# A change to a kernel

A Trainium2 kernel in raw Bass. Each change is traced through the code before it is run; then its result is given, and at the end why.

## The inputs

From the reference program:

~~~python
D_MODEL = 1024
BATCH = 1
SEQ = 128
DEPTH = 2
DEC_BATCH = 1
DEC_SEQ = 512
PAST_LEN = 128
GRID_W = 64
EPS = 1e-6
ROPE_THETA = 10000.0
ROPE_DIM = 32
Q_BLOCK = 128
F32 = jnp.float32
H_A = 4
DK_A = ROPE_DIM
DV_A = 2 * DK_A
W_A = H_A * DV_A
H_B = 8
NOPE_B = 64
ROPE_B = ROPE_DIM
DV_B = 64
W_B = H_B * DV_B
Q_RANK_B = 256
KV_RANK_B = 128
H_C = 4
DK_C = 64
DV_C = 64
W_QK_C = H_C * DK_C
W_C = H_C * DV_C
CONV_C = 3
CHUNK_C = 64
MIX_W = W_A + W_B + W_C
A_Q = 0
A_K = A_Q + H_A * 2 * DK_A
A_V = A_K + H_A * 2 * DK_A
B_QC = A_V + W_A
B_KVC = B_QC + Q_RANK_B
B_KR = B_KVC + KV_RANK_B
C_QKV = B_KR + ROPE_B
C_G = C_QKV + 2 * W_QK_C + W_C
C_BF = C_G + W_C
C_BB = C_BF + H_C
C_AF = C_BB + H_C
C_AB = C_AF + H_C
P_IN = C_AB + H_C
PEER_HEADS = 8
N_KEYS = 128
N_EXPERTS = N_KEYS * N_KEYS
PEER_TOPK = 16
PEER_DQ = 256
PEER_BLOCK = 128
kernel_name = 'hybrid_diffusion_prefix_step'
~~~

The reference program's inputs, by name, type and shape:

~~~text
x_prompt: float32 [1, 128, 1024]
x_sample: float32 [1, 512, 1024]
cache_a_k: float32 [1, 2, 128, 4, 2, 32]
cache_a_v: float32 [1, 2, 128, 4, 64]
cache_b_ckv: float32 [1, 2, 128, 128]
cache_b_krope: float32 [1, 2, 128, 32]
state_c_fwd: float32 [1, 2, 4, 64, 64]
state_c_bwd: float32 [1, 2, 4, 64, 64]
c: float32 [1, 1024]
c_ctx: float32 [1024]
w_mod: float32 [2, 1024, 6144]
b_mod: float32 [2, 6144]
g_norm1: float32 [2, 1024]
w_in: float32 [2, 1024, 2224]
lam_q1: float32 [2, 32]
lam_k1: float32 [2, 32]
lam_q2: float32 [2, 32]
lam_k2: float32 [2, 32]
g_subln: float32 [2, 64]
g_qc: float32 [2, 256]
w_uq: float32 [2, 256, 768]
g_kvc: float32 [2, 128]
w_ukv: float32 [2, 128, 1024]
conv_c: float32 [2, 3, 768]
a_log_f: float32 [2, 4]
a_log_b: float32 [2, 4]
dt_bias_f: float32 [2, 4]
dt_bias_b: float32 [2, 4]
g_onorm: float32 [2, 64]
w_out: float32 [2, 1024, 1024]
g_norm2: float32 [2, 1024]
w_pq: float32 [2, 1024, 2048]
peer_keys: float32 [2, 8, 2, 128, 128]
peer_u: float32 [2, 16384, 1024]
peer_v: float32 [2, 16384, 1024]
g_final: float32 [1024]
~~~

## The kernel

This version passes the check below. Parts that the changes do not touch are left out, as marked.

~~~python
import math
from contextlib import ExitStack
import numpy as np
import concourse.bass as bass
from concourse import mybir
F32 = mybir.dt.float32
U32 = mybir.dt.uint32
ALU = mybir.AluOpType
ACT = mybir.ActivationFunctionType
AX = mybir.AxisListType
P = 128
D, L = 1024, 2
KT = D // P
# ... lines 14 to 19 left out
WCH = 512
EARLY = 4
LATE = 8
LATE_STEPS = 2 * KT
# ... lines 24 to 32 left out
KS_LEVEL = 2
AHEAD = 2
SLOTS = NH * TOPK
ITEMS = NT * NH
ROWS = ITEMS * TOPK
C = 4
UNITS = C * NT
UNIT = 2 * TOPK
MARKS = 18
UR = VR = 8
LAG = 4
WR = 4
SUBS = 6
R_SUB, R_QC, R_KVC, R_ON, R_LAM, R_ALOG, R_DT, R_LI, R_OFF, R_END = 0, 64, 320, 448, 512, 640, 648, 656, 658, 659
V_BMOD, V_G1, V_G2, V_CONV, V_END = 0, 48, 56, 64, 82
NEG = -3.0e38
def kcol(t):
    return 0 if t == 0 else P * (t + 1)
class Chain:
    def __init__(self, eng, sem):
        self.eng, self.sem, self.n = eng, sem, 0
    def mark(self, ins):
        self.n += 1
        ins.then_inc(self.sem, 1)
        return self.n
    def wait(self, n):
        self.eng.wait_ge(self.sem, n)
    def link(self, ins):
        self.wait(self.mark(ins))
class Prog:
    def __init__(self, nc, dram):
        self.nc, self.d = nc, dram
        self.sems = {}
        self.idle = []
    def sem(self, name):
        if name not in self.sems:
            self.sems[name] = self.idle.pop() if self.idle else self.nc.alloc_semaphore(name)
        return self.sems[name]
    def names_of(self, stage, *args):
# ... lines 72 to 79 stand in the diff
    shape[axis] = n
    return a.to_broadcast(shape)
def start(p):
    nc, d, sem = p.nc, p.d, p.sem
    with nc.Block() as block:
        @block.sync
        def _(sp):
            sp.dma_start(p.cons[:, :], d["consts"]).then_inc(sem("load_const"), 16)
            sp.dma_start(p.rope[:, :, :, :], d["rope"]).then_inc(sem("load_const"), 16)
            sp.dma_start(p.sc[:, :, :], d["cond"]).then_inc(sem("load_cond"), 16)
            sp.dma_start(p.x[:, 0, :], d["xp"]).then_inc(sem("load_const"), 16)
            sp.dma_start(p.x[:, 1:NT, :], d["xs"]).then_inc(sem("load_const"), 16)
            sp.wait_ge(sem("load_const"), 64)
        @block.scalar
        def _(act):
            act.wait_ge(sem("load_cond"), 16)
            nc.scalar.activation(p.sc[:, :, :], p.sc[:, :, :], ACT.Silu).then_inc(sem("silu_c"), 1)
            act.wait_ge(sem("silu_c"), 1)
def mod_and_project(p, lay):
    nc, d, sem = p.nc, p.d, p.sem
    ps = p.ps
    wsem = [sem(f"load_w{i}") for i in range(3)]
    first_fm = EARLY
    tm_order = (2, 0, 1)
    first_tm = EARLY + len(FM_CHUNKS)
    w_late = p.wlate
    sums_late = p.qkv[:, 0:4, :].rearrange("p t n -> p (t n)").rearrange("p (b g n) -> p b g n", b=3, g=2)
    jobs = []
# ... lines 108 to 123 left out
    with nc.Block() as block:
        @block.sync
        def _(sp):
            sp.dma_start(p.vec[:, :], d["vecs"][bass.ds(lay, 1)].rearrange("a p n -> p (a n)")).then_inc(sem("load_vec"), 16)
            sp.dma_start(p.row[:, :], d["rows"][bass.ds(lay, 1)].to_broadcast([P, R_END])).then_inc(sem("load_row"), 16)
# ... lines 129 to 131 left out
            for c in order:
                if c == "late":
                    for half in range(2):
                        if i >= 1:
                            sp.wait_ge(sem("late_sum"), LATE_STEPS * (i - 1) + KT * (half + 1))
                        if half == 0:
                            sp.wait_ge(sem("bias_zero"), 1)
                            sp.dma_start(p.bias[0:1, i % 2, :], d["b_late"][bass.ds(lay, 1), i]).then_inc(sem(f"load_bias{i % 2}"), 16)
                        a = (EARLY + i) * WCH
                        sp.dma_start(w_late[:, 4 * half:4 * half + 4, :],
                                     d["w_mod"][bass.ds(lay, 1), :, 4 * half:4 * half + 4, a:a + WCH].rearrange("a p k n -> p (a k) n")
# ... lines 143 to 149 left out
                if c < EARLY:
                    src = d["w_mod"][bass.ds(lay, 1), :, :, c * WCH:(c + 1) * WCH]
                    w = WCH
                elif c >= first_tm:
                    a, b = TM_CHUNKS[tm_order[c - first_tm]]
                    src = d["w_in_tm"][bass.ds(lay, 1), :, :, a:b]
                    w = b - a
                else:
                    a, b = FM_CHUNKS[c - first_fm]
                    src = d["w_in_fm"][bass.ds(lay, 1), :, :, a:b]
                    w = b - a
                sp.dma_start(w_of(c)[:, :, 0:w], src.rearrange("a p k n -> p (a k) n")).then_inc(wsem[c % 3], 16)
        @block.scalar
        def _(act):
            for t in range(NT):
                if t >= 1:
                    act.wait_ge(sem("square1"), t)
                nc.scalar.activation(p.junk[:, :], p.x[:, t, :], ACT.Square,
                                     accum_out=p.ss1[:, t:t + 1]).then_inc(sem("square1"), 1)
            act.wait_ge(sem("square1"), NT)
            nc.scalar.activation(p.rt1[:, 0:NT], p.ss1[:, 0:NT], ACT.Sqrt, bias=p.eps[:, 0:1],
                                 scale=1.0 / D).then_inc(sem("root1"), 1)
            for t in range(NT):
                act.wait_ge(sem("turned1"), t + 1)
                for q in range(2):
                    nc.scalar.activation(p.hT[:, 4 * q:4 * q + 4, t * P:(t + 1) * P],
                                         ps[1 + 2 * (t % 2) + q].rearrange("p (k n) -> p k n", k=4), ACT.Copy).then_inc(sem("xn_out"), 1)
            for j, (kind, c, i, a, b) in enumerate(jobs):
                act.wait_ge(sem("proj"), j + 1)
                if kind == "late" and i >= 1 and a == 0:
                    act.wait_ge(sem("row_store"), 16 * i)
                dst, src = proj_evac(p, j, kind, i, a, b)
                nc.scalar.activation(dst, src, ACT.Copy).then_inc(sem("proj_out"), 1)
                if kind == "late" and a == 1:
                    act.wait_ge(sem("proj_out"), j + 1)
                    nc.scalar.dma_start(d["mid_rows"][i // 2:i // 2 + 1, :, WCH * (i % 2):WCH * (i % 2) + WCH],
                                        p.mrow[0:1, :, :]).then_inc(sem("row_store"), 16)
            act.wait_ge(sem("row_store"), 16 * LATE)
        @block.vector
        def _(dve):
# ... lines 190 to 213 left out
            for g, cols in enumerate((slice(0, P), slice(P, TOK))):
                for k in range(KT):
# ... lines 216 to 218 left out
            for i in range(LATE):
                if i >= 3:
                    dve.wait_ge(sem("proj"), late_until[i - 3])
                for k in range(KT):
# ... lines 223 to 236 left out
        @block.tensor
        def _(pe):
            for t in range(NT):
# ... lines 240 to 242 left out
                for k in range(KT):
# ... lines 244 to 246 left out
            for c in range(EARLY + 1):
                if c < EARLY:
# ... lines 249 to 251 left out
                    for k in range(KT):
                        last = nc.tensor.matmul(ps[5 + c % 2][0:2, :], p.sc[:, k, :], w_of(c)[:, k, :],
                                                start=(k == 0), stop=(k == KT - 1))
# ... lines 255 to 263 left out
            for j, (kind, c, i, a, b) in enumerate(jobs):
# ... lines 265 to 269 left out
                if j < 2:
                    pe.wait_ge(sem("h_ready"), KT * (j + 1))
# ... lines 272 to 277 left out
                for k in range(KT):
                    if kind == "tm":
                        last = nc.tensor.matmul(bank[:, 0:b - a], p.hT[:, k, i * P:(i + 1) * P],
                                                w_of(c)[:, k, 0:b - a], start=(k == 0), stop=(k == KT - 1))
                    else:
                        lo, hi = (0, P) if i == 0 else (P, TOK)
                        last = nc.tensor.matmul(bank[:, 0:hi - lo], w_of(c)[:, k, b * P:(b + 1) * P],
                                                p.hT[:, k, lo:hi], start=(k == 0), stop=(k == KT - 1))
# ... lines 286 to 298 left out
def tm_product(p, pe, j, bank):
# ... lines 300 to 302 left out
    for k in range(KT):
        mm = p.nc.tensor.matmul(bank, p.hT[:, k, t * P:(t + 1) * P], p.wtm[:, c, k, :], start=(k == 0), stop=(k == KT - 1))
# ... lines 305 to 310 left out
def conv(p):
    nc, sem, ps = p.nc, p.sem, p.ps
    with nc.Block() as block:
        @block.vector
        def _(dve):
            own = Chain(dve, sem("dve_conv"))
            for pair in range(3):
                for tap in range(3):
                    for b in (2 * pair, 2 * pair + 1):
                        w = p.vec[:, V_CONV + 3 * b + tap:V_CONV + 3 * b + tap + 1]
                        x = p.qkvT[:, b, tap:tap + LINE - 2]
                        if tap == 0:
                            n = own.mark(nc.vector.tensor_scalar(p.convd[:, b, :], x, w, None, ALU.mult))
                        else:
                            own.wait(6 * pair + 2 * tap - 1 + b % 2)
                            n = own.mark(nc.vector.scalar_tensor_tensor(
                                out=p.convd[:, b, :], in0=x, scalar=w, in1=p.convd[:, b, :],
                                op0=ALU.mult, op1=ALU.add))
        @block.scalar
        def _(act):
            for b in range(6):
                act.wait_ge(sem("dve_conv"), 6 * (b // 2) + 5 + b % 2)
                nc.scalar.activation(p.convd[:, b, :], p.convd[:, b, :], ACT.Silu).then_inc(sem("conv_silu"), 1)
            nc.scalar.activation(p.proj[:, :, GATE:BF], p.proj[:, :, GATE:BF], ACT.Silu).then_inc(sem("gate_silu"), 1)
            act.wait_ge(sem("gate_silu"), 1)
            for j in range(CONV_JOBS):
                tm_copy(p, act, j, ps[5 + j])
            for t in range(NT):
                for h, (a, b) in enumerate(((0, 512), (512, 768))):
                    act.wait_ge(sem("conv_turned"), 2 * t + h + 1)
                    nc.scalar.activation(p.qkv[:, t, a:b], ps[(2 * t + h) % 8][:, 0:b - a],
                                         ACT.Copy).then_inc(sem("qkv_out"), 1)
        @block.tensor
        def _(pe):
            for j in range(CONV_JOBS):
                tm_product(p, pe, j, ps[5 + j])
            for t in range(NT):
                lo = 0 if t == 0 else 130 + P * (t - 1)
                for h, (a, b) in enumerate(((0, 4), (4, 6))):
                    j = 2 * t + h
                    pe.wait_ge(sem("conv_silu"), b)
                    if j >= 8:
                        pe.wait_ge(sem("qkv_out"), j - 7)
                    if j == 5:
                        pe.wait_ge(sem("tm_out"), CONV_JOBS)
                    for k in range(a, b):
                        last = nc.tensor.transpose(ps[j % 8][:, (k - a) * P:(k - a + 1) * P],
                                                   p.convd[:, k, lo:lo + P], p.ident)
                    last.then_inc(sem("conv_turned"), 1)
def delta(p, lay):
    nc, sem, ps = p.nc, p.sem, p.ps
# ... lines 362 to 368 left out
    with nc.Block() as block:
        @block.sync
        def _(sp):
            sp.wait_ge(sem("states_zero"), 1)
            sp.wait_ge(sem("step0"), 1)
            sp.wait_ge(sem("step1"), 1)
            for d, name in enumerate(("sf", "sb")):
                sp.dma_start(p.d["out_" + name][bass.ds(lay, 1)].rearrange("l h d v -> d (l h) v"),
                             p.state[:, d, :, :]).then_inc(sem("store"), 16)
            sp.wait_ge(sem("store"), 32)
            for d, name in enumerate(("sf", "sb")):
                sp.dma_start(p.state[:, d, :, :],
                             p.d["in_" + name][bass.ds(lay, 1)].rearrange("l h d v -> d (l h) v")).then_inc(sem("load_state"), 16)
        @block.gpsimd
        def _(pool):
            nc.gpsimd.memset(p.state[:, :, :, :], 0.0).then_inc(sem("states_zero"), 1)
            for s in range(NT):
                for lvl in range(1, LEVELS):
                    for d in range(2):
                        pool.wait_ge(sem(f"lt_ready{d}"), s + 1)
                        n = doubling(s, lvl)
                        if n >= 2:
                            pool.wait_ge(sem(f"t1{d}"), n - 1)
                        nc.gpsimd.tensor_tensor(p.mlt[:, d, lvl_buf(n), :, :], p.lt[:, d, :, :],
                                                bc(p.lmask[:, d, lvl, :], 1, HC), ALU.mult).then_inc(sem(f"mlt{d}"), 1)
        @block.scalar
        def _(act):
# ... lines 396 to 440 left out
        @block.vector
        def _(dve):
# ... lines 443 to 470 left out
            for s in range(NT):
                for d in range(2):
                    t, c = tile_of(s, d), 4 * d
                    dve.wait_ge(sem(f"rows{d}"), s + 1)
# ... lines 475 to 521 left out
                for d in range(2):
                    t, c = tile_of(s, d), 4 * d
                    dve.wait_ge(sem(f"w{d}"), s + 1)
                    nc.vector.tensor_tensor(p.w[:, d, :, :], heads(ps[4 * d + 1][:, 0:256]),
                                            bc(p.bet[:, t, c:c + 4], 2, 64), ALU.mult).then_inc(sem(f"w_out{d}"), 1)
# ... lines 527 to 537 left out
        @block.tensor
        def _(pe):
# ... lines 540 to 553 left out
            for s in range(NT):
                for d in range(2):
# ... lines 556 to 567 left out
                    mm.then_inc(sem(f"rows{d}"), 1)
# ... lines 569 to 629 left out
                for d in range(2):
                    B = ps[4 * d:4 * d + 4]
                    pe.wait_ge(sem(f"w_out{d}"), s + 1)
# ... lines 633 to 677 left out
    nc, sem = p.nc, p.sem
# ... lines 679 to 691 left out
def prepare_attention(p, lay):
    nc, d, sem, ps = p.nc, p.d, p.sem, p.ps
# ... lines 694 to 712 left out
    with nc.Block() as block:
        @block.sync
        def _(sp):
            one = bass.ds(lay, 1)
            sp.dma_start(p.cak[:, :], d["cache_a_k"][one].rearrange("l p n -> p (l n)")).then_inc(sem("load_cache"), 16)
            sp.dma_start(p.cav[:, :], d["cache_a_v"][one].rearrange("l p n -> p (l n)")).then_inc(sem("load_cache"), 16)
            sp.dma_start(p.cckv[:, :], d["cache_ckv"][one].rearrange("l p n -> p (l n)")).then_inc(sem("load_cache"), 16)
            sp.dma_start(p.ckr[:, 64:96], d["cache_kr"][one].rearrange("l p n -> p (l n)")).then_inc(sem("load_cache"), 16)
            sp.dma_start(p.wuq[:, :, :], d["w_uq"][one].rearrange("l p k n -> p (l k) n")).then_inc(sem("load_wuq"), 16)
            sp.dma_start(p.wukn[:, :], d["w_ukn"][one].rearrange("l p n -> p (l n)")).then_inc(sem("load_wuk"), 16)
            sp.dma_start(p.wukv[:, :], d["w_ukv"][one].rearrange("l p n -> p (l n)")).then_inc(sem("load_wuk"), 16)
            sp.dma_start(d["out_ak"][one].rearrange("l p n -> p (l n)"), p.proj[:, 0, KA:VA]).then_inc(sem("store_ctx"), 16)
            sp.dma_start(d["out_av"][one].rearrange("l p n -> p (l n)"), p.proj[:, 0, VA:QC]).then_inc(sem("store_ctx"), 16)
            sp.wait_ge(sem("normed"), 1)
            sp.dma_start(d["out_ckv"][one].rearrange("l p n -> p (l n)"), p.proj[:, 0, KVC:KR]).then_inc(sem("store_ctx"), 16)
            sp.dma_start(d["out_kr"][one].rearrange("l p n -> p (l n)"), p.proj[:, 0, KR:GATE]).then_inc(sem("store_ctx"), 16)
            sp.wait_ge(sem("store_ctx"), 64)
            for name in p.delta_sems:
                sp.sem_clear(sem(name))
        @block.gpsimd
        def _(pool):
            nc.gpsimd.memset(p.krp[:, :, 0:64], 0.0).then_inc(sem("pads"), 1)
            nc.gpsimd.memset(p.ckr[:, 0:64], 0.0).then_inc(sem("pads"), 1)
        @block.scalar
        def _(act):
# ... lines 738 to 764 left out
        @block.vector
        def _(dve):
            own = Chain(dve, sem("dve_prep"))
            low_norm(p, dve, own)
            delta_out(p, dve, own)
            for i in range(2):
                q1 = R_LAM + 64 * i
                nc.vector.tensor_tensor_reduce(out=p.junk[:, 512 + 32 * i:544 + 32 * i], in0=p.row[:, q1:q1 + 32], in1=p.row[:, q1 + 32:q1 + 64],
                                               scale=1.0, scalar=0.0, op0=ALU.mult, op1=ALU.add,
                                               accum_out=p.lam[:, i:i + 1]).then_inc(sem("lam_dot"), 1)
            for j, (kind, t, half) in enumerate(jobs):
                if not on_vector[j]:
                    continue
                dve.wait_ge(sem("p_mm"), j + 1)
                b = ps[j % 8]
                if kind == "kn":
                    lo, hi = (0, 512) if half == 0 else (512, KEYS)
                    nc.vector.tensor_copy(p.kTb[0:64, t, lo:hi], b[0:64, 0:hi - lo]).then_inc(sem("p_evd"), 1)
                else:
                    nc.vector.tensor_copy(p.vb[:, t, :], b[:, :]).then_inc(sem("p_evd"), 1)
            for t in range(1, NT):
                copied(dve, at[("uq", t, 1)])
                x = p.qb[:, t % 2, :].rearrange("p (h c) -> p h c", c=96)[:, :, 64:96]
                own.wait(own.n)
                rope(p, own, x, HB, t, p.ru, p.rv2).then_inc(sem("q_roped"), 1)
                dve.wait_ge(sem("q_roped"), t)
        @block.tensor
        def _(pe):
            for j, (kind, t, half) in enumerate(jobs):
# ... lines 794 to 806 left out
                            last = nc.tensor.transpose(b[:, i * P:(i + 1) * P], c, p.ident)
                elif kind == "low":
                    if t < NT:
                        pe.wait_ge(sem("normed"), 2 * t + 2)
                    cols = ([p.proj[:, t, QC:QC + P], p.proj[:, t, QC + P:KVC], p.proj[:, t, KVC:KR], p.krp[:, t, :]] if t < NT
                            else [None, None, p.cckv[:, :], p.ckr[:, :]])
                    for i, c in enumerate(cols):
                        if c is not None:
                            last = nc.tensor.transpose(b[0:c.shape[1], i * P:(i + 1) * P], c, p.ident)
                elif kind == "kn":
                    if (t, half) == (0, 0):
                        pe.wait_ge(sem("load_wuk"), 32)
                        copied(pe, at[("low", NT, 0)])
                    lo, hi = (0, 512) if half == 0 else (512, KEYS)
                    last = nc.tensor.matmul(b[0:64, 0:hi - lo], p.wukn[:, t * 64:t * 64 + 64], p.ckvT[:, lo:hi], start=True, stop=True)
                elif kind == "v":
                    last = nc.tensor.matmul(b[:, :], p.ckvT[:, t * P:(t + 1) * P], p.wukv[:, :], start=True, stop=True)
                elif kind == "uq":
                    if (t, half) == (0, 0):
                        pe.wait_ge(sem("load_wuq"), 16)
                    for k in range(2):
                        last = nc.tensor.matmul(b[:, 0:384], p.qcT[:, k, t * P:(t + 1) * P], p.wuq[:, k, half * 384:half * 384 + 384],
                                                start=(k == 0), stop=(k == 1))
                else:
                    copied(pe, at[("uq", t, 1)])
                    if t >= 1:
                        pe.wait_ge(sem("q_roped"), t)
                    for h in range(4):
# ... lines 835 to 842 stand in the diff
    for i, g in enumerate(long):
        groups.append(g)
        if i % (NT - 1) == NT - 2:
            groups.append(short[i // (NT - 1)])
    for *heads, t in groups:
        for kind, h in zip(heads[::2], heads[1::2]):
            maps += [(t, h, 0), (t, h, 1)] if kind == "a" else [(t, h, None)]
            outs.append((kind, t, h, len(maps)))
    out_after = {n: (o, kind, t, h) for o, (kind, t, h, n) in enumerate(outs)}
    def keys(t):
        return (0, P) if t == 0 else (P, KEYS)
    def value(kind, t, kt, h):
        if kind == "b":
            return p.vb[:, kt, h * 64:h * 64 + 64]
        if kt == 1:
            return p.cav[:, h * 64:h * 64 + 64]
        return p.proj[:, 0 if kt == 0 else kt - 1, VA + h * 64:VA + h * 64 + 64]
    A, B = 32.0 ** -0.5, 96.0 ** -0.5
    def score_bank(m):
        return (0, 2, 6)[m % 3]
# ... lines 863 to 868 stand in the diff
                t, h, i = maps[m]
                lo, hi = keys(t)
                s = score_bank(m)
                if m >= 3:
                    pe.wait_ge(sem("a_exp"), m - 2)
                if i is None:
                    q = p.qTb[:, h, t * P:(t + 1) * P]
                    k = p.kTb[:, h, lo:hi]
                else:
                    c = 2 * h + i
                    r = 32 * (c % 4)
                    q = p.qTa[r:r + 32, c // 4, t * P:(t + 1) * P]
                    k = p.kTa[r:r + 32, c // 4, lo:hi]
                n = min(hi - lo, 512)
                last = nc.tensor.matmul(ps[s][:, 0:n], q, k[:, 0:n], start=True, stop=True)
                if hi - lo > 512:
                    last = nc.tensor.matmul(ps[s + 1][:, 0:P], q, k[:, 512:640], start=True, stop=True)
                last.then_inc(sem("a_scores"), 1)
            def turn(o):
                kind, t, h, n = outs[o]
                pe.wait_ge(sem("a_weighed"), o + 1)
                if o >= 1:
                    pe.wait_ge(sem("a_turned_out"), o)
                src = p.prob[:, (n - 1) % PROBS, :]
                for j in range((keys(t)[1] - keys(t)[0]) // P):
                    if j == 4:
                        pe.wait_ge(sem("a_out"), o)
                    last = nc.tensor.transpose(ps[4 + j // 4][:, (j % 4) * P:(j % 4 + 1) * P], src[:, j * P:(j + 1) * P], p.ident)
# ... lines 897 to 919 left out
        @block.scalar
        def _(act):
# ... lines 922 to 952 left out
        @block.vector
        def _(dve):
# ... lines 955 to 1020 left out
def routing_steps():
    steps, before_row = [], []
    for c in range(C):
        first = (-1, -1, 2, 22)[c]
        for b in range(4):
            steps.append(("q", 0, c, b))
            before_row.append(first if first < 0 else first + 4 * b)
        steps.append(("s", 0, c, 0))
        before_row.append(first if first < 0 else first + 16)
# ... lines 1030 to 1038 left out
    sem, v = p.sem, p.nc.vector
# ... lines 1040 to 1084 left out
        own.eng.wait_ge(sem("gate_exp"), k + 1)
        own.wait(own.n)
        v.reciprocal(p.r_gs[:, 0:1], p.r_gs[:, 1:2])
        own.mark(v.scalar_tensor_tensor(out=p.r_e[:, :], in0=p.r_ex[:, a, :], scalar=float(NK), in1=p.r_ex[:, b, :],
                                        op0=ALU.mult, op1=ALU.add))
        own.wait(own.n)
        cols = slice(h * TOPK, h * TOPK + TOPK)
        v.tensor_scalar(p.eidx[:, t, cols], p.r_e[:, :], p.row[:, R_OFF:R_OFF + 1], None,
                        ALU.add).then_inc(sem("routed"), 1)
        own.mark(v.tensor_scalar(p.gat[:, t, cols], p.r_gate[:, :], p.r_gs[:, 0:1], None, ALU.mult))
def top_gates(p, act, k):
    act.wait_ge(p.sem("centred"), k + 1)
    p.nc.scalar.activation(p.r_gate[:, :], p.r_gate[:, :], ACT.Exp, accum_out=p.r_gs[:, 1:2]).then_inc(p.sem("gate_exp"), 1)
def tail(p, lay):
    nc, d, sem, ps = p.nc, p.d, p.sem, p.ps
    steps, before_row = routing_steps()
    def spread(sp, tile, row, done):
        sp.dma_start(tile, row.to_broadcast([P, D])).then_inc(sem(done), 16)
    def block_of(g, c, b):
        return 4 * C * g + 4 * c + b
    def unit(g, c, t):
        return c if g == 0 else C + (NT - 1) * c + t - 1
    def sum_banks(u):
        return ps[2 * (u % 2)], ps[2 * (u % 2) + 1]
    def query_bank(m):
        return ps[2 + m % 2] if m < 4 else ps[4 + m % 2]
    def score_bank(u):
        return ps[2] if u == 0 else ps[6 + u % 2]
# ... lines 1113 to 1124 stand in the diff
            for g in range(2):
                spread(sp, p.rows[:, 2, g, :], d["mid_rows"][1][g:g + 1, :], "load_sh2")
            sp.dma_start(p.keysT[:, :], d["keysT"][bass.ds(lay, 1)].rearrange("l p n -> p (l n)")).then_inc(sem("load_keys"), 16)
            for i in range(8 * C):
                if i >= WR:
                    sp.wait_ge(sem("pq_mm"), i - WR + 1)
                sp.dma_start(p.wq[:, i % WR, :, :], d["w_pq"][bass.ds(lay, 1), i % (4 * C)].rearrange("l p k n -> p (l k) n")
                             ).then_inc(sem(f"load_q{i % WR}"), 16)
                if i == 7:
                    for g in range(2):
                        spread(sp, p.gt2[:, g, :], d["mid_rows"][3][g:g + 1, :], "load_gt2")
            for name in p.front_sems:
                sp.sem_clear(sem(name))
        @block.gpsimd
        def _(pool):
            pool.wait_ge(sem("wout_mm"), 2 * NT)
            def gather(ring, slots, table, done, n):
                t, col = place(n)
                nc.gpsimd.indirect_dma_start(out=ring[:, n % slots, :], out_offset=None, in_=d[table],
                                             in_offset=bass.IndirectOffsetOnAxis(ap=p.eidx[:, t, col:col + 1], axis=0)
                                             ).then_inc(sem(f"{done}{n % slots}"), 16)
            for n in range(ROWS + LAG):
                if n < ROWS:
                    if n % TOPK == 0:
                        pool.wait_ge(sem("routed"), n // TOPK + 1)
                    if n >= UR:
                        pool.wait_ge(sem("dots"), n - UR + 1)
                    gather(p.u, UR, "peer_u", "u_in", n)
                m = n - LAG
                if m >= 0:
                    if m == 0:
                        pool.wait_ge(sem("h2_ready"), NT)
                    if m >= VR:
                        pool.wait_ge(sem("row_free"), m - VR + 1)
                    gather(p.v, VR, "peer_v", "v_in", m)
        @block.vector
        def _(dve):
            own, top = Chain(dve, sem("dve_out")), Chain(dve, sem("piece"))
            before = dve.snap(lay * (16 * (ROWS // UR)))
            dve.wait_ge(sem("load_sc2"), 48)
            for g in range(2):
                nc.vector.scalar_tensor_tensor(out=p.rows[:, 1, g, :], in0=p.rows[:, 1, g, :], scalar=1.0, in1=p.g2row,
                                               op0=ALU.add, op1=ALU.mult).then_inc(sem("gain2"), 1)
            dve.wait_ge(sem("gain2"), 2)
            dve.wait_ge(sem("load_gt1"), 32)
            dve.wait_ge(sem("load_sh2"), 32)
            def norm(t):
# ... lines 1172 to 1174 left out
                own.link(nc.vector.scalar_tensor_tensor(out=p.mixed[:, t, :], in0=p.x[:, t, :], scalar=p.rt1[:, t:t + 1],
                                                        in1=p.rows[:, 1, g, :], op0=ALU.mult, op1=ALU.mult))
                nc.vector.tensor_tensor(p.mixed[:, t, :], p.mixed[:, t, :], p.rows[:, 2, g, :], ALU.add).then_inc(sem("h2_ready"), 1)
            def residual(t):
                g = 0 if t == 0 else 1
                for c in range(2):
# ... lines 1181 to 1183 left out
                    own.link(nc.vector.tensor_tensor(p.gated[:, cols], ps[4 + j % 4], p.rows[:, 0, g, cols], ALU.mult))
                    nc.vector.tensor_tensor(p.x[:, t, cols], p.x[:, t, cols], p.gated[:, cols], ALU.add).then_inc(sem("res1"), 1)
# ... lines 1186 to 1212 left out
            def add_unit(u):
                t, _ = unit_of(u)
# ... lines 1215 to 1225 left out
            for n in range(ROWS):
                t, _ = place(n)
                k, s = divmod(n, TOPK)
                dve.wait_ge(sem(f"u_in{n % UR}"), before + 16 * (n // UR + 1))
                nc.vector.tensor_tensor_reduce(out=p.u[:, n % UR, :], in0=p.u[:, n % UR, :], in1=p.mixed[:, t, :], scale=1.0,
# ... lines 1231 to 1241 left out
        @block.scalar
        def _(act):
# ... lines 1244 to 1247 left out
            def square(t):
# ... lines 1249 to 1251 left out
                nc.scalar.activation(p.rt1[:, t:t + 1], p.ss1[:, t:t + 1], ACT.Sqrt, bias=p.eps[:, 0:1], scale=1.0 / D).then_inc(sem("root2"), 1)
# ... lines 1253 to 1294 left out
            def diags(q):
                act.wait_ge(sem("weights"), q + 1)
                for n in (2 * q, 2 * q + 1):
                    if n >= VR:
                        act.wait_ge(sem("row_free"), n - VR + 1)
                    nc.scalar.activation(p.diag[:, n % VR, :], p.ident, ACT.Copy, scale=p.wgt[:, q % 8, n % 2:n % 2 + 1]).then_inc(sem("diags"), 1)
# ... lines 1301 to 1315 left out
        @block.tensor
        def _(pe):
# ... lines 1318 to 1324 left out
            def project(t):
                for c in range(2):
                    j = 2 * t + c
                    if t == 0:
                        pe.wait_ge(sem(f"load_wout{c}"), 16)
                    if j >= 4:
                        pe.wait_ge(sem("res1"), j - 3)
                    for k in range(KT):
                        turned = (p.mixedT[:, UNTURNED.index(k), t * P:(t + 1) * P] if k in UNTURNED
                                  else p.mixed[:, t, k * P:(k + 1) * P])
                        last = nc.tensor.matmul(ps[4 + j % 4][:, :], turned, p.wout[:, c, k, :],
                                                start=(k == 0), stop=(k == KT - 1))
                    last.then_inc(sem("wout_mm"), 1)
            def turn(t):
# ... lines 1339 to 1341 left out
                for k in range(KT):
                    last = nc.tensor.transpose(ps[k // 4][:, (k % 4) * P:(k % 4 + 1) * P], p.mixed[:, t, k * P:(k + 1) * P], p.ident)
                last.then_inc(sem("h2_turned"), 1)
            def step(j):
                kind, g, c, i = steps[j]
                if kind == "q":
# ... lines 1348 to 1353 left out
                    for k in range(KT):
                        last = nc.tensor.matmul(query_bank(m)[:, 0:hi - lo], p.wq[:, m % WR, k, :], p.h2T[:, k, lo:hi],
                                                start=(k == 0), stop=(k == KT - 1))
# ... lines 1357 to 1386 left out
            before = pe.snap(lay * (16 * (ROWS // VR)))
            pe.wait_ge(sem("h2T_out"), 2 * NT)
            for n in range(ROWS):
# ... lines 1390 to 1395 left out
                pe.wait_ge(sem(f"v_in{n % VR}"), before + 16 * (n // VR + 1))
                pe.wait_ge(sem("diags"), n + 1)
                for c, bank in enumerate(sum_banks(u)):
                    mm = nc.tensor.matmul(bank, p.diag[:, n % VR, :], p.v[:, n % VR, 512 * c:512 * c + 512],
                                          start=(s == 0), stop=(s == UNIT - 1))
                mm.then_inc(sem("row_free"), 1)
def finish(p):
    nc, d, sem = p.nc, p.d, p.sem
    with nc.Block() as block:
        @block.scalar
        def _(act):
            for t in range(NT):
                if t >= 1:
                    act.wait_ge(sem("square1"), t)
                nc.scalar.activation(p.junk[:, :], p.x[:, t, :], ACT.Square, accum_out=p.ss1[:, t:t + 1]).then_inc(sem("square1"), 1)
            act.wait_ge(sem("square1"), NT)
            nc.scalar.activation(p.rt1[:, 0:NT], p.ss1[:, 0:NT], ACT.Sqrt, bias=p.eps[:, 0:1], scale=1.0 / D).then_inc(sem("root1"), 1)
        @block.vector
        def _(dve):
            dve.wait_ge(sem("root1"), 1)
            own = Chain(dve, sem("dve_mod"))
            own.link(nc.vector.reciprocal(p.rt1[:, 0:NT], p.rt1[:, 0:NT]))
            dve.wait_ge(sem("load_vec"), 16)
            for t in range(NT):
                nc.vector.scalar_tensor_tensor(out=p.x[:, t, :], in0=p.x[:, t, :], scalar=p.rt1[:, t:t + 1], in1=p.tmp[:, :],
                                               op0=ALU.mult, op1=ALU.mult).then_inc(sem("y_ready"), 1)
        @block.sync
        def _(sp):
            sp.dma_start(p.tmp[:, :], d["g_final"].to_broadcast([P, D])).then_inc(sem("load_vec"), 16)
            sp.wait_ge(sem("y_ready"), 1)
            sp.dma_start(d["yp"], p.x[:, 0, :]).then_inc(sem("store_y"), 16)
            sp.wait_ge(sem("y_ready"), NT)
            sp.dma_start(d["ys"], p.x[:, 1:NT, :]).then_inc(sem("store_y"), 16)
            sp.wait_ge(sem("store_y"), 32)
def build(nc, dram):
    p = Prog(nc, dram)
    with ExitStack() as ctx:
        p.psall = ctx.enter_context(nc.psum_tensor("psall", [P, 8 * 512], F32))
        p.ps = [p.psall[:, 512 * i:512 * i + 512] for i in range(8)]
        p.score2 = lambda s, nk: p.psall[:, 512 * s:512 * s + nk]
        sb = p.sb
        p.x = sb(ctx, "x", [P, NT, D])
        p.cons = sb(ctx, "cons", [P, CONS])
        p.rope = sb(ctx, "rope", [P, 2, 4, 32])
        p.sc = sb(ctx, "sc", [P, KT, 2])
        p.vec = sb(ctx, "vec", [P, V_END])
        p.row = sb(ctx, "row", [P, R_END])
        p.mod = sb(ctx, "mod", [P, 16, 2])
        p.A1 = sb(ctx, "A1", [P, KT, 2])
        p.ss1 = sb(ctx, "ss1", [P, 8])
        p.rt1 = sb(ctx, "rt1", [P, 8])
        p.junk = sb(ctx, "junk", [P, D])
# ... lines 1448 to 1453 left out
        for r in range(UR):
            p.sem(f"u_in{r}")
        for r in range(VR):
# ... lines 1457 to 1459 left out
        with nc.Fori(0, L) as lay:
            layer(p, lay)
# ... lines 1462 to 1464 left out
        p.tmp = sb(ctx, "tmp", [P, D])
        finish(p)
def layer(p, lay):
    sb = p.sb
    with ExitStack() as whole:
        p.mixed = sb(whole, "mixed", [P, NT, D])
        p.hT = p.mixed[:, :, :].rearrange("p t n -> p (t n)").rearrange("p (k n) -> p k n", k=KT)
        with ExitStack() as c1:
            p.proj = sb(c1, "proj", [P, NT, TM])
            p.sso = sb(c1, "sso", [P, NT, 4])
            p.oC = sb(c1, "oC", [P, NT, 256])
            p.rl = sb(c1, "rl", [P, 2, NT])
            p.ssl = sb(c1, "ssl", [P, 2, NT])
            p.krp = sb(c1, "krp", [P, NT, 96])
            with ExitStack() as c2:
                p.qkv = sb(c2, "qkv", [P, NT, 768])
                p.lmask = sb(c2, "lmask", [P, 2, LEVELS, P])
                p.wtm = sb(c2, "wtm", [P, 2, KT, WCH])
                with ExitStack() as c3:
                    p.qkvT = sb(c3, "qkvT", [P, 6, LINE])
                    with ExitStack() as c4:
                        p.wlate = sb(c4, "wlate", [P, KT, WCH])
                        p.bias = sb(c4, "bias", [P, 2, WCH])
                        p.xn = sb(c4, "xn", [P, 2, D])
                        p.mrow = sb(c4, "mrow", [2, 2, WCH])
                        p.w0 = sb(c4, "w0", [P, KT, WCH])
                        mod_and_project(p, lay)
# ... lines 1492 to 1494 left out
                with ExitStack() as c3:
# ... lines 1496 to 1521 left out
                    p.delta_sems = p.names_of(delta, lay)
            with ExitStack() as c2:
                p.qTa = sb(c2, "qTa", [P, 2, TOK])
                p.kTa = sb(c2, "kTa", [P, 2, KEYS])
                p.cav = sb(c2, "cav", [P, 256])
                p.lam = sb(c2, "lam", [P, 8])
                p.vb = sb(c2, "vb", [P, 6, 512])
                p.qTb = sb(c2, "qTb", [96, HB, TOK])
                p.kTb = sb(c2, "kTb", [96, HB, KEYS])
                with ExitStack() as c3:
                    p.cak = sb(c3, "cak", [P, 256])
                    p.cckv = sb(c3, "cckv", [P, 128])
                    p.ckr = sb(c3, "ckr", [P, 96])
                    p.qcT = sb(c3, "qcT", [P, 2, TOK])
                    p.ckvT = sb(c3, "ckvT", [P, KEYS])
                    p.wuq = sb(c3, "wuq", [P, 2, 768])
                    p.wukn = sb(c3, "wukn", [P, 512])
                    p.wukv = sb(c3, "wukv", [P, 512])
                    p.qb = sb(c3, "qb", [P, 2, 768])
                    p.ru = sb(c3, "ru", [P, 512])
                    p.rv2 = sb(c3, "rv2", [P, 512])
                    prepare_attention(p, lay)
                p.idle += [p.sem(name) for name in p.delta_sems]
                with ExitStack() as c3:
                    p.prob = sb(c3, "prob", [P, PROBS, 640])
                    p.probT = sb(c3, "probT", [P, 2, 640])
                    p.mx = sb(c3, "mx", [P, 4])
                    p.nmax = sb(c3, "nmax", [P, 4])
                    p.esum = sb(c3, "esum", [P, 4])
# ... lines 1551 to 1568 stand in the diff
            p.qp0 = sb(c1, "qp0", [P, 2, 4, P])
            p.qp1 = sb(c1, "qp1", [P, 4, 4 * P])
            p.sub = sb(c1, "sub", [P, SUBS, 512])
            p.mixedT = p.sub[:, 1:6, :].rearrange("p a (b n) -> p (a b) n", b=1).rearrange("p a n -> p (a n)").rearrange("p (k n) -> p k n", k=len(UNTURNED))
            p.diag = sb(c1, "diag", [P, VR, P])
            p.y = p.junk
            p.r_top = sb(c1, "r_top", [P, 2, TOPK])
            p.r_ix = sb(c1, "r_ix", [P, 2, TOPK], U32)
            p.r_ixf = sb(c1, "r_ixf", [P, 2, TOPK])
            p.r_cand = sb(c1, "r_cand", [P, TOPK * TOPK])
            p.r_best = sb(c1, "r_best", [P, TOPK])
            p.r_pos = sb(c1, "r_pos", [P, TOPK], U32)
            p.r_ij = sb(c1, "r_ij", [P, 2, TOPK], U32)
            p.r_ijf = sb(c1, "r_ijf", [P, 2, TOPK])
            p.r_gate = sb(c1, "r_gate", [P, TOPK])
            p.r_gs = sb(c1, "r_gs", [P, 2])
            p.r_pick = sb(c1, "r_pick", [P, 2, TOPK, TOPK])
            p.r_ex = sb(c1, "r_ex", [P, 2, TOPK])
            p.r_e = sb(c1, "r_e", [P, TOPK])
            p.dot = sb(c1, "dot", [P, 8, 2])
            p.act2 = sb(c1, "act2", [P, 8, 2])
            p.wgt = sb(c1, "wgt", [P, 8, 2])
            p.front_sems = sorted(set(p.sems) - p.outer - set(p.delta_sems))
            p.tail_sems = p.names_of(tail, lay)
CONS = 4 * P + 18
def constants():
    i = np.arange(P)
    c = np.zeros((P, CONS), np.float32)
    c[:, 0:P] = np.eye(P)
    c[:, P:2 * P] = 1.0
    upper = (i[:, None] <= i[None, :]).astype(np.float32)
    c[:, 2 * P:3 * P] = upper
    c[:, 3 * P:4 * P] = upper.T
    joins = np.zeros((P, 2, LEVELS, P), np.float32)
    for lvl in range(LEVELS):
        b = 2 ** lvl
        join = ((i[:, None] // (2 * b) == i[None, :] // (2 * b)) & (i[:, None] // b % 2 == 0) & (i[None, :] // b % 2 == 1))
        joins[:, 0, lvl] = join
        joins[:, 1, lvl] = join.T
    c[:, 4 * P:4 * P + 16] = np.arange(16)
    c[:, 4 * P + 16] = EPS
    c[:, 4 * P + 17] = 1.0
    t = np.arange(512)
    n_freq = 8
    freqs = (np.float32(10000.0) ** (-np.arange(n_freq, dtype=np.float32) / n_freq)).astype(np.float32)
    ar = (t // 64).astype(np.float32)[:, None] * freqs
    ac = (t % 64).astype(np.float32)[:, None] * freqs
    ang = np.concatenate([ar, ar, ac, ac], axis=-1)
    sign = np.repeat([-1.0, 1.0, -1.0, 1.0], 8).astype(np.float32)
    tables = np.stack([np.cos(ang), np.sin(ang) * sign]).astype(np.float32)
    rope = tables.reshape(2, 4, P, 32).transpose(2, 0, 1, 3)
    return c, joins, np.ascontiguousarray(rope)
def lay_out(i):
    f = {n: np.asarray(a) for n, a in i.items()}
    def kmajor(w):
        l, k, n = w.shape
# ... lines 1625 to 1632 left out
    li = [0.8 - 0.6 * math.exp(-0.3 * l) for l in range(L)]
    layer_consts = np.array([[v, 1.0 - v, l * NK * NK] for l, v in enumerate(li)], np.float32)
    rows = np.concatenate([f["g_subln"], f["g_qc"], f["g_kvc"], f["g_onorm"]] + lam
# ... lines 1636 to 1639 left out
    out = {
        "consts": cons, "joins": joins, "rope": rope,
        "cond": np.stack([f["c_ctx"].reshape(KT, P).T, f["c"].reshape(KT, P).T], axis=2),
        "xp": f["x_prompt"].reshape(P, D),
        "xs": f["x_sample"].reshape(4, P, D).transpose(1, 0, 2),
        "vecs": vecs, "rows": rows,
# ... lines 1646 to 1650 left out
        "w_out": kmajor(f["w_out"]),
        "b_late": f["b_mod"].reshape(L, 12, 1, WCH)[:, EARLY:], "g_norm2": f["g_norm2"],
        "w_pq": f["w_pq"].reshape(L, KT, P, 4 * C, P).transpose(0, 3, 2, 1, 4),
        "keysT": f["peer_keys"].reshape(L, 16, NK, P).transpose(0, 3, 1, 2).reshape(L, P, 16 * NK),
        "peer_u": f["peer_u"].reshape(L * NK * NK, D), "peer_v": f["peer_v"].reshape(L * NK * NK, D),
        "g_final": f["g_final"].reshape(1, D),
    }
    return {n: np.ascontiguousarray(a, dtype=np.float32) for n, a in out.items()}
MIDS = {"mid_rows": (4, 2, D)}
OUTS = {"yp": (P, D), "ys": (P, 4, D), "out_ak": (L, P, 256), "out_av": (L, P, 256), "out_ckv": (L, P, 128),
        "out_kr": (L, P, 32), "out_sf": (L, HC, 64, 64), "out_sb": (L, HC, 64, 64)}
def kernel(**inputs):
# ... lines 1663 to 1666 left out
    dram = {n: nc.dram_tensor("in_" + n, a.shape, F32, kind="ExternalInput").ap() for n, a in arrays.items()}
# ... lines 1668 to 1672 left out
    return (r["yp"].reshape(1, P, D), r["ys"].transpose(1, 0, 2).reshape(1, 4 * P, D),
# ... lines 1674 to 1676 left out
~~~

## The check

Each version is built for the chip and then run in the instruction-level simulator with its race detector on. The run must end, and the outputs must be finite and agree with the reference within bounds. A version can fail by a data race, a semaphore race, a deadlock, NaN or inf, wrong values, a read of memory that it has not written, or a refusal by the build. The simulator fills memory that was never written with NaN and refuses most reads of bytes that still belong to an earlier tile.

## Change 1, to the kernel above

~~~diff
--- before.py
+++ after.py
@@ -72,8 +72,8 @@
         known = set(self.sems)
         stage(self, *args)
         return sorted(set(self.sems) - known)
-    def sb(self, ctx, name, shape, dt=F32):
-        return ctx.enter_context(self.nc.sbuf_tensor(name, shape, dt))
+    def sb(self, ctx, name, shape, dt=F32, side=None):
+        return ctx.enter_context(self.nc.sbuf_tensor(name, shape, dt, side=side))
 def bc(ap, axis, n):
     a = ap.unsqueeze(axis)
     shape = list(a.shape)
@@ -835,8 +835,8 @@
                         hh = 4 * half + h
                         last = nc.tensor.transpose(b[0:96, h * P:(h + 1) * P], p.qb[:, t % 2, hh * 96:hh * 96 + 96], p.ident)
                 last.then_inc(sem("p_mm"), 1)
-def attend(p):
-    nc, sem, ps = p.nc, p.sem, p.ps
+def attend(p, lay):
+    nc, d, sem, ps = p.nc, p.d, p.sem, p.ps
     maps, outs = [], []
     short, long = ([("b", 2 * g, "a", g, "b", 2 * g + 1, t) for t in tiles for g in range(HA)] for tiles in ((0,), range(1, NT)))
     groups = []
@@ -863,6 +863,11 @@
     def sums_of(kind):
         return ps[5][:, P:P + 64] if kind == "a" else ps[5][0:64, P:2 * P]
     with nc.Block() as block:
+        @block.sync
+        def _(sp):
+            for c in range(2):
+                sp.dma_start(p.wout[:, c, :, :], d["w_out"][bass.ds(lay, 1), :, :, WCH * c:WCH * c + WCH].rearrange("l p k n -> p (l k) n")
+                             ).then_inc(sem(f"load_wout{c}"), 16)
         @block.tensor
         def _(pe):
             def scores(m):
@@ -1113,12 +1118,8 @@
     with nc.Block() as block:
         @block.sync
         def _(sp):
-            for c in range(2):
-                sp.dma_start(p.wout[:, c, :, :], d["w_out"][bass.ds(lay, 1), :, :, WCH * c:WCH * c + WCH].rearrange("l p k n -> p (l k) n")
-                             ).then_inc(sem(f"load_wout{c}"), 16)
-                if c == 0:
-                    for g in range(2):
-                        spread(sp, p.rows[:, 0, g, :], d["mid_rows"][0][g:g + 1, :], "load_gt1")
+            for g in range(2):
+                spread(sp, p.rows[:, 0, g, :], d["mid_rows"][0][g:g + 1, :], "load_gt1")
             for g in range(2):
                 spread(sp, p.rows[:, 1, g, :], d["mid_rows"][2][g:g + 1, :], "load_sc2")
             spread(sp, p.g2row, d["g_norm2"][bass.ds(lay, 1)], "load_sc2")
@@ -1551,18 +1552,17 @@
                     p.r01 = sb(c3, "r01", [P, 2, 2])
                     p.ssa = sb(c3, "ssa", [P, NT, 4])
                     p.gsub = sb(c3, "gsub", [P, 64])
-                    attend(p)
+                    p.u = sb(whole, "u", [P, UR, D], side="right")
+                    p.wout = p.u[:, :, :].rearrange("p (c k) n -> p c (k n)", c=2).rearrange("p c (k n) -> p c k n", k=KT)
+                    attend(p, lay)
         p.gt2 = sb(whole, "gt2", [P, 2, D])
         p.gat = sb(whole, "gat", [P, NT, SLOTS])
         p.eidx = sb(whole, "eidx", [P, NT, SLOTS], U32)
         with ExitStack() as c1:
-            ring = sb(c1, "ring", [P, UR + VR, D])
-            p.u = ring[:, 0:UR, :]
-            p.v = ring[:, UR:UR + VR, :]
-            p.wout = ring[:, 0:8, :].rearrange("p (c k) n -> p c (k n)", c=2).rearrange("p c (k n) -> p c k n", k=KT)
-            p.rows = ring[:, 8:14, :].rearrange("p (v g) n -> p v g n", v=3)
-            p.gated = ring[:, 14, :]
-            p.g2row = ring[:, 15, :]
+            p.v = sb(c1, "v", [P, VR, D])
+            p.rows = p.v[:, 0:6, :].rearrange("p (v g) n -> p v g n", v=3)
+            p.gated = p.v[:, 6, :]
+            p.g2row = p.v[:, 7, :]
             p.h2T = sb(c1, "h2T", [P, KT, TOK])
             p.keysT = sb(c1, "keysT", [P, 16 * P])
             p.wq = sb(c1, "wq", [P, WR, KT, P])
~~~

### Trace

1. The diff, hunk by hunk.
- `sb` gains `side=None` and passes it to `nc.sbuf_tensor`.
- `attend` takes `lay` and binds `d` to `p.d`.
- `attend` gets a sync body with two DMAs into `p.wout`, which increment `load_wout0` and `load_wout1` by 16 each.
- `tail`'s sync body loses those two DMAs and keeps the two `load_gt1` spreads.
- In `layer`, `p.u` is allocated on `whole` with `side="right"` before `attend(p, lay)`, with `p.wout` as a view of it. `ring` goes. `p.v` becomes its own tensor, and `p.rows`, `p.gated` and `p.g2row` become views of `p.v`.

2. Views. `p.u` is [128, 8, 1024]. With `c=2` the first rearrange gives c, 4 rows of 1024 = 4096 elements; the second, with k = KT = 8, gives 8 x 512. So `wout[:, 0]` covers rows 0 to 3 and `wout[:, 1]` rows 4 to 7. Each DMA source is [128, 8, 512], the same shape. The old ring rows 8 to 13 become `p.v` rows 0 to 5, row 14 becomes row 6, and row 15 becomes row 7. `v=3` on 6 rows gives g = 2. The shapes and aliases match the old ones.

3. Who writes `p.wout` before PE reads it? `attend`'s sync issues c = 0 and c = 1. In `tail`, `project(0)` does `pe.wait_ge(sem(f"load_wout{c}"), 16)` before the first matmul of each c. One DMA of 16 feeds each semaphore, so 16 is the full count, which the Trainium skill on DMA names as the point at which all data has landed. Later t reuse the same PE queue. Nothing else printed in `attend` touches `p.u` or `p.wout`.

4. Can the load cross the end of `attend`'s block and hit something? The bytes are held by `whole`, so closing c3, c2 and c1 does not release them. `gt2`, `gat`, `eidx`, `v` and the rest are then allocated from the other side. A DMA still in flight therefore writes only `p.u`, and no tail tensor shares its bytes.

5. Earlier users of those addresses. `p.u` may lie where stage buffers of `mod_and_project`, `delta` or `prepare_attention` lay. The new DMA starts in a later block. Stores in flight are the hazard: `prepare_attention`'s sync waits `store_ctx` at 64, `delta`'s waits `store` at 32, and ACT waits `row_store` at `16 * LATE`. On the second layer the previous users of `p.u` are the gathers and the dot products: DVE waits every `u_in` and its in-place ops belong to the finished tail block. The overwrite is ordered.

6. Stack order. `p.u` enters `whole` while c1, c2 and c3 are open. The left stack closes c3, c2, c1, then takes gt2, gat, eidx and later returns them in reverse. On the right `p.u` is the only tensor. When `whole` closes, the order is eidx, gat, gt2, u, mixed, which is last-in-first-out on each side.

7. Space in `attend`, where growth is 8 x 1024 x 4 = 32768 bytes. Printed outer tensors: x 20480, cons 2120, rope 1024, sc 64, vec 328, row 2636, mod 128, A1 64, ss1 and rt1 64, junk 4096, in all 31004. `mixed` adds 20480: 51484. `TM` is left out; the input columns of A, the low-rank parts, the gate and 16 scalars suggest 1456, so proj is 29120, and sso 80, oC 5120, rl and ssl 80, krp 1920 bring 87804. With 768 keys, c2 is 5120 + 6144 + 1024 + 32 + 12288 + 20480 + 24576 = 69664: 157468. c3 has probT 5120, about 400 of small tensors and 2560 x `PROBS`; with u the total is near 195760 + 2560 x `PROBS`. The SBUF page of the Trainium skill gives about 208 KiB usable. Up to 6 slots fit; `PROBS` is left out. With 4 slots about 7 KB remain. No exact total can be formed, and the figure does not show an overflow.

8. Space in `tail`: the old ring took 65536; `u` and `v` take 32768 each. There is no growth.

9. Semaphores move sets. `load_wout0/1` are now created while `attend` is traced, so `p.front_sems`, computed before `names_of(tail, lay)`, includes them, and `tail_sems` does not. They are cleared in the loop `for name in p.front_sems: sp.sem_clear(sem(name))` at the end of tail's sync. Does that clear race with PE's wait? The loop `for i in range(8 * C)` runs i = 0 to 31. At i = 4 sync waits `pq_mm` >= 1, at i = 16 it waits 13, at i = 31 it waits 28. `pq_mm` comes from query matmuls on PE reading `p.h2T`, made from `turn(t)` on normalised rows, which need `residual(t)` after `project(t)`. The exact PE interleave is left out, but the first query steps still come behind the projection whose output they need. The `load_wout` waits at t = 0 therefore precede the 28th `pq_mm`, and both DMAs' increments have landed by then. The clear is ordered after both.

10. Is the clear done once per layer, so the second layer begins at 0? Yes: the loop body clears each front semaphore. Leaving the pair out of `tail_sems` loses nothing, and `attend` adds 16 again from 0.

11. Recycled semaphores. `p.idle` receives the delta semaphores just before `attend`, so `load_wout0` may take one. The sync body of `prepare_attention` clears `p.delta_sems` in the previous block, and the names in `delta_sems` are subtracted from `front_sems`, while the new names stay in it. `attend` takes two more and `tail` two fewer, so the peak is unchanged.

12. Removed block and its neighbours. The gt1 spreads read `mid_rows`, whose stores were waited at `row_store`. They write `p.v` rows 0 and 1; DVE waits `load_gt1` at 32, two DMAs of 16. The first `u` gather still follows `pool.wait_ge(sem("wout_mm"), 2 * NT)`, so it cannot overwrite `wout` early. The first `v` gather follows `h2_ready` = NT, after the last reads of rows 1 and 2; row 0 and `gated` are used in `residual(t)`, before `norm(t)`.

13. Names in `attend`: outer statements printed do not rebind `d` or `lay`. `tail` still has `lay`.

14. Weighing. The riskiest new access is the `w_out` load that outlives `attend`'s block; it is closed by `p.u` being held in `whole` and by the `load_wout{c}` wait at 16. The second risk is the clear moved to `front_sems`, closed by `pq_mm` >= 28. What remains is the space in `attend` with `PROBS` unseen, and the builder's treatment of `side`. The forecast is a pass.

Verdict before the run: it passes the check (chance of passing: 84 in 100).

### Result

The version passed the check. It also gave the right result on a Trainium2 chip.

## Why change 1 passed

A near version read memory that it had not written, or went out of bounds:

~~~text
RuntimeError: Attempt to read data for sbuf tensor u (id: 115) accessed memory that's potentially conflicting with
  - gsub (line 78, 
~~~

From that version to this one:

~~~diff
--- before.py
+++ after.py
@@ -62,5 +62,4 @@
 class Prog:
     def __init__(self, nc, dram):
-        self.used = 0
         self.nc, self.d = nc, dram
         self.sems = {}
@@ -74,12 +73,6 @@
         stage(self, *args)
         return sorted(set(self.sems) - known)
-    def sb(self, ctx, name, shape, dt=F32):
-        size = math.prod(shape[1:])
-        tile = ctx.enter_context(self.nc.sbuf_tensor(name, shape, dt))
-        self.used += size
-        ctx.callback(self.give_back, size)
-        return tile
-    def give_back(self, size):
-        self.used -= size
+    def sb(self, ctx, name, shape, dt=F32, side=None):
+        return ctx.enter_context(self.nc.sbuf_tensor(name, shape, dt, side=side))
 def bc(ap, axis, n):
     a = ap.unsqueeze(axis)
@@ -1560,7 +1553,6 @@
                     p.ssa = sb(c3, "ssa", [P, NT, 4])
                     p.gsub = sb(c3, "gsub", [P, 64])
-                    p.first = p.used
-                    p.pre = sb(c3, "pre", [P, UR, D])
-                    p.wout = p.pre[:, :, :].rearrange("p (c k) n -> p c (k n)", c=2).rearrange("p c (k n) -> p c k n", k=KT)
+                    p.u = sb(whole, "u", [P, UR, D], side="right")
+                    p.wout = p.u[:, :, :].rearrange("p (c k) n -> p c (k n)", c=2).rearrange("p c (k n) -> p c k n", k=KT)
                     attend(p, lay)
         p.gt2 = sb(whole, "gt2", [P, 2, D])
@@ -1597,7 +1589,4 @@
             p.act2 = sb(c1, "act2", [P, 8, 2])
             p.wgt = sb(c1, "wgt", [P, 8, 2])
-            sb(c1, "space", [P, p.first - p.used])
-            p.u = sb(c1, "u", [P, UR, D])
-            p.wout = p.u[:, :, :].rearrange("p (c k) n -> p c (k n)", c=2).rearrange("p c (k n) -> p c k n", k=KT)
             p.front_sems = sorted(set(p.sems) - p.outer - set(p.delta_sems))
             p.tail_sems = p.names_of(tail, lay)
~~~

The easiest place to break it is the handover of the early weight load from `attend` to `tail`. The DMA writes `p.wout` in `attend`, and PE reads those bytes in a later block, after many tensors are freed and allocated. One line keeps this right: `p.u = sb(whole, "u", [P, UR, D], side="right")`. The tensor stays open across both stages, and reader and writer use the same tensor. `load_wout0` and `load_wout1` are each waited at 16 before PE's first read of that half, and the gathers into `p.u` still wait for `wout_mm` at `2 * NT`.

The near version loaded into `pre`, held by `c3`, then allocated a second tensor `u` after filler `space` of `p.first - p.used` elements, hoping for the same bytes. Its message says that a read of `u` touched memory potentially conflicting with `gsub`, a tensor of the closed `c3`. Likely the read was PE's of `p.wout`. Nothing had written those bytes as `u`, and `gsub` stands directly before `pre`, so an element count that misses padding would also put `u` on it. The deciding rule is from the check's text: the simulator refuses most reads of bytes that still belong to an earlier tile.

The trace in hindsight. The forecast was right. Step 4, with step 3, decided it: `whole` holds the bytes, and both the load and PE's read go through views of `p.u`. The recount agrees: 31004, 51484, 87804, 69664 and 157468 bytes, and waits of 1, 13 and 28 on `pq_mm`. Step 7 rests on left-out `TM` and `PROBS`, so its total was an estimate; step 9 rests on an unprinted PE interleave, and steps 4 and 6 on how the builder treats `side`. The pass settles the space and that the build accepts `side="right"`; the check raised no race over the clear moved to `front_sems`, and the chip run gave the right result.

To carry over. When a load is moved into an earlier stage than its reader, check that one tensor, held by a scope that encloses both stages, is written and read. A second tensor placed by a size count to land on the freed bytes does not inherit them.
